# A change to a kernel

A Trainium2 kernel in raw Bass. Each change is traced through the code before it is run; then its result is given, and at the end why.

## The inputs

From the reference program:

~~~python
D_MODEL = 1024
BATCH = 1
SEQ = 1024
DEPTH = 1
DEC_BATCH = 8
DEC_SEQ = 1
PAST_LEN = 1024
PAGE_SIZE = 128
HEAD_DIM = 64
A_HEADS = 8
A_KV_HEADS = 4
A_GROUP = A_HEADS // A_KV_HEADS
D_ATTN = A_HEADS * HEAD_DIM
IDX_HEADS = 8
IDX_DIM = 64
TOPK_MAX = 256
Q_BLOCK = 128
N_BUCKETS = 32
MAX_DISTANCE = 128
H_HEADS = 8
H_KEY = 64
H_VAL = 64
D_HKEY = H_HEADS * H_KEY
D_HGRN = H_HEADS * H_VAL
HG_CHUNK = 64
D_MIX = D_ATTN + D_HGRN
EPS = 1e-6
SPLIT_WIDTHS = (D_ATTN, A_KV_HEADS * HEAD_DIM, A_KV_HEADS * HEAD_DIM, D_ATTN,
                IDX_HEADS * IDX_DIM, IDX_HEADS, IDX_DIM,
                D_HKEY, D_HKEY, D_HGRN, D_HGRN)
D_IN = sum(SPLIT_WIDTHS)
kernel_name = 'hymba_dsa_hgrn2_step'
F32 = jnp.float32
_drawn_inputs = setup_inputs
def setup_inputs(seed: int = 0) -> dict:
    key = jax.random.key(seed)
    ks = jax.random.split(key, 16)
    n_pages = PAST_LEN // PAGE_SIZE
    n_pool = (DEC_BATCH * n_pages * 5) // 4
    nrm = jax.random.normal
    page_table = jax.random.permutation(ks[0], n_pool)[:DEC_BATCH * n_pages]
    page_table = page_table.reshape(DEC_BATCH, n_pages).astype(jnp.int32)
    return {
        'x_prompt': nrm(ks[1], (BATCH, SEQ, D_MODEL), F32),
        'x_sample': nrm(ks[2], (DEC_BATCH, DEC_SEQ, D_MODEL), F32),
        'cache_k': nrm(ks[3], (DEPTH, n_pool, PAGE_SIZE, A_KV_HEADS, HEAD_DIM), F32),
        'cache_v': nrm(ks[4], (DEPTH, n_pool, PAGE_SIZE, A_KV_HEADS, HEAD_DIM), F32),
        'cache_ik': nrm(ks[5], (DEPTH, n_pool, PAGE_SIZE, IDX_DIM), F32),
        'state_hgrn': 0.5 * nrm(ks[6], (DEPTH, DEC_BATCH, H_HEADS, H_KEY, H_VAL), F32),
        'page_table': page_table,
        'rel_bias': 0.5 * nrm(ks[7], (N_BUCKETS, A_HEADS), F32),
        'ln_g': 1.0 + 0.1 * nrm(ks[8], (DEPTH, D_MODEL), F32),
        'w_in': nrm(ks[9], (DEPTH, D_MODEL, D_IN), F32) * D_MODEL ** -0.5,
        'q_norm_g': 1.0 + 0.1 * nrm(ks[10], (DEPTH, HEAD_DIM), F32),
        'k_norm_g': 1.0 + 0.1 * nrm(ks[11], (DEPTH, HEAD_DIM), F32),
        'hgrn_lb': nrm(ks[12], (DEPTH + 1, D_HKEY), F32),
        'hgrn_norm_g': 1.0 + 0.1 * nrm(ks[13], (DEPTH, H_VAL), F32),
        'w_out': nrm(ks[14], (DEPTH, D_MIX, D_MODEL), F32) * D_MIX ** -0.5,
    }
def setup_inputs(seed=0):
    import zlib
    import numpy as np
    out = dict(_drawn_inputs(seed))
    spreads = {}
    factors = {'rel_bias': 3.125, 'q_norm_g': 8.0}
    for name, (base, spread) in spreads.items():
        noise = np.random.default_rng([zlib.crc32(name.encode()), seed]).standard_normal(out[name].shape)
        drawn = base * np.exp(spread * noise) if base else spread * noise
        out[name] = __import__('jax').numpy.asarray(drawn.astype(out[name].dtype))
    for name, factor in factors.items():
        out[name] = (out[name] * factor).astype(out[name].dtype)
    return out
~~~

## The kernel

This version passes the check below. Parts that the changes do not touch are left out, as marked.

~~~python
import numpy as np
import concourse.bass as bass
from concourse import mybir
from contextlib import ExitStack
F32 = mybir.dt.float32
F32R = mybir.dt.float32r
BF16 = mybir.dt.bfloat16
F16 = mybir.dt.float16
I32 = mybir.dt.int32
ACT = mybir.ActivationFunctionType
ALU = mybir.AluOpType
AX = mybir.AxisListType
P = 128
D = 1024
KC = D // P
T = 1024
NT = T // P
SB = 8
TT = T + SB
PAST = 1024
NPG = PAST // P
NPOOL = 80
HD = 64
AH, KVH, IH, HH = 8, 4, 8, 8
NG = HH // 2
SUB = 32
NSUB = P // SUB
TOPK = 256
EPS = 1e-6
NEG = -1e30
UNSEEN = -3e38
UW = 256
NEAR = 2 * P
NCONST_ = 17 * 16
UL = 383
ROUNDS = 31
BR = SB * AH
def rows(i):
    return P if i < NT else SB
CHUNKS = [(0, 384), (384, 384), (768, 264)]
UNITS = [("iq", 0), ("iq", 1), ("ix", 0), ("hg", 0), ("hv", 0), ("hv", 1),
         ("hg", 1), ("gh", 0), ("k", 0), ("hg", 2), ("gh", 1), ("q", 0),
         ("hg", 3), ("ga", 0), ("q", 1), ("ga", 1), ("v", 0)]
NU = len(UNITS)
NUO = D // UW
UIX = UNITS.index(("ix", 0))
XW = IH + HD
def width(u):
    return XW if u == UIX else UW
def jobs(u):
# ... lines 51 to 56 stand in the diff
JOB0 = [0]
for _u in range(NU + NUO):
    JOB0.append(JOB0[-1] + len(jobs(_u)))
PJ = 4
STAGED = ("v", "gh", "ga", "q", "k")
HGU = [UNITS.index(("hg", j)) for j in range(NG)]
STG_UNITS = [u for u in range(NU) if UNITS[u][0] in STAGED]
# ... lines 64 to 71 left out
def hymba_step(nc, x_prompt, x_sample, w_main, w_ix, cache_kt, cache_v, cache_ikt, state, pages,
# ... lines 73 to 75 left out
    with ExitStack() as ctx:
        cur = [16512]
# ... lines 78 to 81 left out
        def sb(name, shape, dt=F32):
            off = cur[0]
            cur[0] += (size(shape, dt) + 31) // 32 * 32
            assert cur[0] <= 229344, (name, cur[0])
            return at(name, shape, dt, off)
        def over(start, *parts):
            out = []
            for name, shape, dt in parts:
                out.append(at(name, shape, dt, start))
                start += (size(shape, dt) + 31) // 32 * 32
            out.append(start)
            return out
        def sem(name):
            return ctx.enter_context(nc.semaphore(name))
        def ge(eng, s, v):
            if v > 0:
                eng.wait_ge(s, v)
        IDN = sb("ident", [P])
# ... lines 100 to 105 left out
        IW = sb("index_weight", [NT + 1, IH])
        STAT = sb("x_stats", [4, NT + 1])
# ... lines 108 to 114 left out
        IKNEW = sb("ik_new", [4])
        BITF = sb("bit_value", [ROUNDS])
        BITI = sb("bit", [ROUNDS], I32)
        CNT = sb("count", [7])
        NEED = sb("need", [7])
        U = sb("bits_so_far", [7], I32)
# ... lines 121 to 127 stand in the diff
        E8H = sb("head_select", [BR])
        HM = sb("head_mask", [2 * SB])
        E8B = sb("row_select_b", [BR], BF16)
        IWC = sb("index_weight_col", [1])
        WSEL = sb("index_weight_sel", [SB])
        HMT = sb("head_mask_tmp", [SB])
        MX = sb("row_max", [8])
# ... lines 135 to 146 stand in the diff
        QS, KA, KB, _ = over(XR0, ("qT_stack", [AH, T], F32R), ("kT_high_low", [KVH, T], F32R),
                             ("kT_low_high", [KVH, T], F32R))
        KS_, VS_, _ = over(XR0, ("keys_T", [2, 2, PAST], F32), ("values", [2, NPG, UW], F32))
        WR = sb("w_raw", [2, 4, UW])
# ... lines 151 to 157 stand in the diff
        S0 = cur[0]
        SC = sb("scores", [SCW])
        SCS = sb("scores_sample", [PAST + 32])
        R0_ = cur[0]
        RB = sb("relu", [2, T])
        XB, _e = over(S0, ("x_rows", [6, D], F32))
# ... lines 164 to 166 left out
        FB, QB, _ = over(R0_, ("decay_log", [T], F32), ("hq", [T], F32))
        PTS, _ = over(R0_, ("pT", [2, NT, P], F32))
# ... lines 169 to 172 left out
        IA = sb("ikT_high_low", [T], F32R)
        IB = sb("ikT_low_high", [T], F32R)
        HV, HK, QI, ATB, HO, _e = over(I0, ("hv", [NT + 1, 512], F32), ("hk", [T], F32), ("q_decayed", [T], F32),
                               ("intra", [2, 2, P], F32), ("ho_rows", [NT, P], F32))
# ... lines 177 to 182 stand in the diff
        KT = sb("k_ref", [NT * SUB * 10])
# ... lines 184 to 186 left out
        ST_OFF = cur[0]
# ... lines 188 to 199 stand in the diff
            ("prob_T", [NPG, BR], F32), ("prob_new", [BR], F32), ("v_new", [SB, UW], F32),
            ("out_by_head", [SB, UW], F32))
        assert _e <= XR0 + 66048
        S0T, VBT, QHP, _e = over(H0, ("state_in", [SB, NG, HD], F32), ("v_spread", [SB, NG, HD], F32),
                                 ("hq_padded", [SB * NG, BR], F32))
        HOSM, _e = over(_e, ("ho_sample", [HD], F32))
# ... lines 206 to 212 stand in the diff
            return PSA[r0:r, bank * 512 + o:bank * 512 + o + n]
        d_q = nc.dram_tensor("q_spill", [TT, 512], F32).ap()
        d_k = nc.dram_tensor("k_spill", [TT, UW], F32).ap()
# ... lines 216 to 219 left out
        d_ut = nc.dram_tensor("bias_spill", [AH, UL], F32)
# ... lines 221 to 230 left out
        def bc(ap, n):
            return bass.AP(ap.tensor, ap.offset, list(ap.ap) + [[0, n]])
        def rep(ap, n):
            return bass.AP(ap.tensor, ap.offset, [ap.ap[0], [0, n]] + list(ap.ap[1:]))
        def f(ap):
            return ap.bitcast(F32)
        def x_rows(i):
            return x_prompt[0, i * P:(i + 1) * P, :] if i < NT else x_sample[:, 0, :]
        OH, REL, _ = over(ST_OFF, ("bucket_of_distance", [UL], F32), ("rel_bias", [AH], F32))
# ... lines 240 to 245 stand in the diff
            link(eng.tensor_scalar(out.bitcast(I32), x.bitcast(I32), -0.5, 1597463007.0, ALU.mult, ALU.add))
            for _ in range(3):
                link(eng.tensor_tensor(tmp, out, out, ALU.mult))
                link(eng.tensor_tensor(tmp, tmp, x, ALU.mult))
                link(eng.tensor_scalar(tmp, tmp, -0.5, 1.5, ALU.mult, ALU.add))
                link(eng.tensor_tensor(out, out, tmp, ALU.mult))
        def load_weights(sp, u):
            w = width(u)
            for h in range(2):
# ... lines 255 to 257 left out
                sp.dma_start(WR[:, h, :, 0:w], src).then_inc(s[f"w_in{h}"], 16)
        def split_w(gp, u):
# ... lines 260 to 269 left out
            for h in range(2):
                gp.wait_ge(s["wh_done"], 2 * u + h + 1)
# ... lines 272 to 301 stand in the diff
            for hh in range(2):
                for b in range(SB):
                    sp.dma_start(VBT[hh * HD:(hh + 1) * HD, b, :, :],
# ... lines 305 to 311 stand in the diff
            for hh in range(2):
                for b in range(SB):
                    sp.dma_start(s_sample[0, b].rearrange("(j a) k v -> a k j v", a=2)[hh],
                                 S0T[hh * HD:(hh + 1) * HD, b, :, :]).then_inc(s["hso_out"], 16)
            sp.wait_ge(s["s_pe"], NA)
            sp.dma_start(VN1[0:1, :, :], v_sample[:, :, 0].rearrange("a b h d -> a b (h d)")).then_inc(s["sm_in"], 16)
            def load_pages(b, dst, src, name, done):
                if b >= 2:
                    sp.wait_ge(s[done], b - 1)
                for g in range(NPG):
                    page = sp.value_load(PT_[0:1, b * NPG + g:b * NPG + g + 1], min_val=0, max_val=NPOOL - 1)
                    if name == "kc_in":
                        sp.dma_start(dst[:, b % 2, :, g * P:(g + 1) * P],
                                     src[bass.ds(page, 1)].rearrange("a d j k -> (a d) j k")).then_inc(s[f"{name}{b % 2}"], 16)
# ... lines 326 to 338 left out
            def load_mix(i):
                ge(sp, s["mix_done"], i - 1)
                for dst, src in ((HOR, d_ho), (HGR, d_gh), (AGR, d_ga)):
                    sp.dma_start(dst[0:rows(i), i % 2, :], src[row0(i):row0(i) + rows(i), :])\
                        .then_inc(s[f"mix_in{i % 2}"], 16)
            sp.wait_ge(s["ks_pe"], SB)
            sp.wait_ge(s["ho_out"], 16 * NG)
# ... lines 346 to 348 left out
            for kv in range(KVH):
                sp.dma_start(d_ao.rearrange("b (k g d) -> k g b d", g=2, d=HD)[kv],
# ... lines 351 to 357 stand in the diff
            def y_part(n, a, b):
                u, i = n // (NT + 1), n % (NT + 1)
                c = slice(u * UW, (u + 1) * UW)
# ... lines 361 to 383 left out
            sp.wait_ge(s["y_out0"], NY * 8)
# ... lines 385 to 419 stand in the diff
            link(gp.tensor_tensor(S0T[:, :, :, :], S0T[:, :, :, :], spread(FS), ALU.mult))
            link(gp.tensor_tensor(VBT[:, :, :, :], VBT[:, :, :, :], spread(KSS), ALU.mult))
            gp.tensor_tensor(S0T[:, :, :, :], S0T[:, :, :, :], VBT[:, :, :, :], ALU.add).then_inc(s["hs_gp"], 1)
# ... lines 423 to 430 left out
            gp.wait_ge(s["sm_pe"], 1)
# ... lines 432 to 443 stand in the diff
                gain(i)
# ... lines 445 to 451 stand in the diff
                i = n // 2
                c = slice(i * P, (i + 1) * P)
                lo, hi = ps(5, 512, HD).rearrange("p (j t) -> p j t", t=P), ps(5, 512, P, HD).rearrange("p (j t) -> p j t", t=P)
                if n == 0:
                    act.wait_ge(s["br_l"], 1)
                act.wait_ge(s["b_pe"], n + 1)
                if n % 2 == 0:
                    act.activation(KA[0:HD, :, c], lo, ACT.Copy)
                    act.activation(KB[HD:P, :, c], hi, ACT.Copy).then_inc(s["b_h"], 1)
                else:
                    act.activation(QS[0:HD, 0:AH:2, c], lo, ACT.Copy)
                    act.activation(QS[HD:P, 1:AH:2, c], hi, ACT.Copy).then_inc(s["b_h"], 1)
            for m in range(NA + 1):
                for n in BUILD.get(m, []):
                    build(n)
                if m < NA:
# ... lines 468 to 471 left out
                    act.activation(PB[:, m % 3, 0:w], ps(2 * (m % 2), w), ACT.Exp, scale=HD ** -0.5, bias=NB[:, h:h + 1],
                                   accum_out=RS[:, t % 2, h:h + 1]).then_inc(s["s_exp"], 1)
# ... lines 474 to 492 left out
            act.activation(PSM[0:BR, 0:PAST + 1], ps(0, PAST + 1, BR), ACT.Exp, scale=HD ** -0.5, bias=NB[0:BR, 0:1],
                           accum_out=RS[0:BR, 0, 0:1]).then_inc(s["ks_exp"], 1)
            act.wait_ge(s["pt_pe"], 1)
# ... lines 496 to 512 stand in the diff
                for h in range(2):
                    n = 2 * i + h
                    act.wait_ge(s["mt_pe"], n + 1)
# ... lines 516 to 530 stand in the diff
                c = slice(i * P, (i + 1) * P)
                lo, hi = ps(5, 512, HD).rearrange("p (j t) -> p j t", t=P), ps(5, 512, P, HD).rearrange("p (j t) -> p j t", t=P)
                dve.wait_ge(s["b_h"], n + 1)
                if n % 2 == 0:
                    dve.tensor_tensor(KB[0:HD, :, c], lo, f(KA[0:HD, :, c]), ALU.subtract)
                    dve.tensor_tensor(KA[HD:P, :, c], hi, f(KB[HD:P, :, c]), ALU.subtract).then_inc(s["b_l"], 1)
# ... lines 537 to 565 left out
            link(dve.reduce_max(MX[0:BR, 0:1], ps(0, PAST + 1, BR), axis=AX.X))
            dve.tensor_scalar(NB[0:BR, 0:1], MX[0:BR, 0:1], -HD ** -0.5, None, ALU.mult).then_inc(s["ks_max"], 1)
            dve.wait_ge(s["ks_exp"], 1)
# ... lines 569 to 585 stand in the diff
                dve.tensor_tensor(MIX[0:r, sl, 0:512], AO[0:r, i, :], AGR[0:r, sl, :], ALU.mult)\
                    .then_inc(s["mix_done"], 1)
            def mix_low(i):
                for h in range(2):
                    n = 2 * i + h
                    dve.wait_ge(s["mt_h"], n + 1)
                    src = ps(6 + n % 2).rearrange("p (k t) -> p k t", t=P)[:, :, 0:rows(i)]
# ... lines 593 to 595 left out
            def add_residual(n):
                r = rows(n % (NT + 1))
                dve.wait_ge(s["job_pe"], JOB0[NU] + n + 1)
                dve.wait_ge(s[f"xr_in{n % 2}"], 16 * (n // 2 + 1))
# ... lines 600 to 611 stand in the diff
            for n in range(NT, NUO * (NT + 1)):
                add_residual(n)
        def pe_tail(pe, unit):
            def build(n):
                i, sl = n // 2, (n // 2) % 2
                pe.wait_ge(s["qk_done"], i + 1)
                ge(pe, s["b_l"], n)
                for j in range(4):
                    src = KR[:, sl, j, :, :].rearrange("p a d -> p (a d)") if n % 2 == 0 else QR[:, sl, j * P:(j + 1) * P]
                    last = pe.transpose(ps(5, P, o=j * P), src, IDN[:, :])
                last.then_inc(s["b_pe"], 1)
# ... lines 623 to 730 left out
        def _(sp):
# ... lines 732 to 759 left out
            for u in range(NU):
                kind, a = UNITS[u]
                if u + 2 < NU:
                    load_weights(sp, u + 2)
                if u == 0:
# ... lines 765 to 778 stand in the diff
                        ge(sp, s["job_act"], n + 1)
                        dst = {"gh": d_gh, "ga": d_ga, "q": d_q, "k": d_k}.get(kind)
# ... lines 781 to 785 left out
                        sp.dma_start(dst, STG[0:rows(i), staged % 4, :]).then_inc(s[f"stg_out{staged % 4}"], 16)
# ... lines 787 to 804 left out
            def link(ins):
                chain[0] += 1
                ins.then_inc(s["gp_chain"], 1)
                gp.wait_ge(s["gp_chain"], chain[0])
# ... lines 809 to 897 left out
        def _(act):
            chain = [0]
            def link(ins):
                chain[0] += 1
                ins.then_inc(s["act_chain"], 1)
                act.wait_ge(s["act_chain"], chain[0])
# ... lines 904 to 949 left out
            def chunk(kind, j, c):
                n = NT * j + c
                if kind == "intra":
# ... lines 953 to 958 left out
                    act.activation(KTN[:, n % 2, :], ps(6 + n % 2, P, o=256), ACT.Copy).then_inc(s["at_act"], 1)
# ... lines 960 to 964 left out
                else:
# ... lines 966 to 971 stand in the diff
                kind, a = UNITS[u]
                form, i, c = jobs(u)[q]
                n = JOB0[u] + q
                act.wait_ge(s["job_pe"], n + 1)
                bank = n % PJ
                r = rows(i) if form == "N" else P
                if kind == "iq":
                    t0, cw = CHUNKS[c]
                    lo, hi = max(2 * P - t0, 0), min(T - t0, cw)
# ... lines 981 to 984 left out
                    if c == 2:
                        act.wait_ge(s["init_gp"], 1)
                        iqp = IQP[:, :, :].rearrange("p a b -> p (a b)")
                        for hh in range(2):
                            for b2 in range(2):
                                last = act.activation(
# ... lines 991 to 998 stand in the diff
                    dst, samp, fn = ((FB, FS, ACT.Sigmoid), (QB, QSS, ACT.Silu))[i]
                    if q == 0 and a > 0:
                        act.wait_ge(s["prep_done"], a)
# ... lines 1002 to 1006 left out
                elif kind in STAGED:
                    g = staged[0]
# ... lines 1009 to 1014 stand in the diff
            act.activation(UT[0:AH, :], ps(6, UL, AH), ACT.Copy, scale=8.0).then_inc(s["tab_act"], 1)
# ... lines 1016 to 1022 left out
            for u in range(NU):
                if u + 1 < NU:
                    high_w(u + 1)
                for q in range(len(jobs(u))):
# ... lines 1027 to 1029 left out
                    for event in EVENTS.get(JOB0[u] + q, ()):
                        chunk(*event)
# ... lines 1032 to 1045 stand in the diff
                        ge(act, s["sc_acc"], m - 1)
                        act.activation(RB[:, m % 2, 0:w], ps(2 * (m % 2), w), ACT.Relu).then_inc(s["sc_relu"], 1)
                    act.wait_ge(s["out_done"], 32)
                    act.wait_ge(s["samp_pe"], 4)
                    act.activation(RSM[0:BR, :], ps(4, PAST + 1, BR), ACT.Relu).then_inc(s["samp_relu"], 1)
            act_tail(act, link, high_w)
        @block.vector
        def _(dve):
            chain = [0]
            def link(ins):
                chain[0] += 1
                ins.then_inc(s["dve_chain"], 1)
                dve.wait_ge(s["dve_chain"], chain[0])
            dve.memset(STAT[:, 0, :], 1.0)
            dve.memset(EPSC[:, :], EPS)
            dve.memset(ONE[:, :], 1.0)
            dve.memset(CNT[:, :], 0.0)
            dve.memset(U[:, :], 0).then_inc(s["init_dve"], 1)
            dve.wait_ge(s["init_dve"], 1)
            dve.wait_ge(s["const_in"], NCONST_)
            dve.tensor_copy(BITI[:, :], BITF[:, :])
            dve.tensor_tensor(OML[:, :], LBR[:, 0, :], LBR[:, 1, :], ALU.subtract).then_inc(s["init_dve"], 1)
            dve.wait_ge(s["lb_act"], 1)
            dve.tensor_scalar(OML[:, :], LB[:, :], -1.0, 1.0, ALU.mult, ALU.add).then_inc(s["lb_done"], 1)
# ... lines 1070 to 1093 left out
            for u in range(UIX):
                for q, (form, i, c) in enumerate(jobs(u)):
                    n = JOB0[u] + q
                    t0, cw = CHUNKS[c]
                    lo, hi = max(2 * P - t0, 0), min(T - t0, cw)
                    j = 2 * UNITS[u][1] + i
                    dst = slice(t0 + lo - 2 * P, t0 + hi - 2 * P)
                    dve.wait_ge(s["job_act"], n + 1)
                    dve.tensor_tensor(IQS[HD:P, 2 * j, dst], ps(n % PJ, hi - lo, HD, o=lo), f(IQS[0:HD, 2 * j, dst]),
# ... lines 1103 to 1114 stand in the diff
            dve.tensor_scalar(WSEL[0:BR, :], HM[0:BR, 8:16], IWC[0:BR, 0:1], None, ALU.mult).then_inc(s["iw_sel"], 1)
            for m in range(IH * 6):
# ... lines 1117 to 1120 left out
                if h == 0:
                    ins = dve.tensor_scalar(sc, RB[:, m % 2, 0:w], IW[:, t, h:h + 1], None, ALU.mult)
# ... lines 1123 to 1125 left out
                ins.then_inc(s["sc_acc"], 1)
# ... lines 1127 to 1140 left out
            def rounds(a, b):
                start = chain[0]
                with dve.Fori(a, b) as it:
                    done = (it - a) * 10 + start
                    dve.scalar_tensor_tensor(CAND[:, :], U[:, :], BITI[:, bass.ds(it, 1)], XM[:, :],
                                             ALU.bitwise_or, ALU.bitwise_xor).then_inc(s["dve_chain"], 1)
                    dve.wait_ge(s["dve_chain"], done + 1)
                    count(lambda k, r: CAND[0:r, k:k + 1].bitcast(F32), ALU.is_ge, done + 1)
                    dve.tensor_scalar(HIT[:, :], CNT[:, :], float(TOPK), BITF[:, bass.ds(it, 1)],
                                      ALU.is_ge, ALU.mult).then_inc(s["dve_chain"], 1)
                    dve.wait_ge(s["dve_chain"], done + 9)
                    dve.tensor_tensor(U[:, :], U[:, :], HIT[:, :], ALU.bitwise_or).then_inc(s["dve_chain"], 1)
                    dve.wait_ge(s["dve_chain"], done + 10)
                chain[0] = start + 10 * (b - a)
# ... lines 1155 to 1158 left out
            def masks():
# ... lines 1160 to 1163 left out
                for k, r, sc, w in tiles:
# ... lines 1165 to 1168 left out
                                                  ALU.is_le, ALU.mult))
                    link(dve.scalar_tensor_tensor(JK[0:r, 0:w], sc, thr, CU[0:r, 0:w], ALU.is_gt, ALU.add))
# ... lines 1171 to 1183 stand in the diff
        @block.tensor
        def _(pe):
            pe.wait_ge(s["const_in"], NCONST_)
            pe.matmul(ps(6, UL, AH), REL[0:32, :], OH[0:32, :], start=True, stop=True).then_inc(s["tab_pe"], 1)
# ... lines 1188 to 1229 left out
            def unit(u, transpose_mix=None):
# ... lines 1231 to 1233 left out
                for q, (form, i, c) in enumerate(jobs(u)):
# ... lines 1235 to 1238 left out
                    if m >= JOB0[NU]:
                        pe.wait_ge(s["y_add"], m - JOB0[NU] + 1)
                    elif m >= 0:
                        pe.wait_ge(s["job_act"], m + 1)
# ... lines 1243 to 1248 left out
                    for k in range(KC):
                        for x, ww in ((XH, WH), (XL, WH), (XH, WL)):
# ... lines 1251 to 1257 stand in the diff
                                                 ww[:, sl, k, 0:w], start=first, stop=final)
                    last.then_inc(s["job_pe"], 1)
# ... lines 1260 to 1263 left out
            pe.wait_ge(s["init_act"], 1)
# ... lines 1265 to 1278 stand in the diff
                pe.wait_ge(s[f"ikc_in{sl}"], 256 * (bp // 2 + 1))
                for c in range(2):
# ... lines 1281 to 1287 stand in the diff
                t, h = m // IH + 2, m % IH
                ge(pe, s["sc_relu"], m - 1)
# ... lines 1290 to 1295 left out
            pe.wait_ge(s["sc_relu"], IH * 6)
# ... lines 1297 to 1309 left out
def _columns():
    q, k, v, ga, iq, ix, hq, hf, hi, gh = 0, 512, 768, 1024, 1536, 2048, 2120, 2632, 3144, 3656
    part = {"iq": iq, "hv": hi, "q": q, "k": k, "v": v, "gh": gh, "ga": ga}
# ... lines 1313 to 1319 stand in the diff
            out.append([(part[kind] + a * UW, UW)])
# ... lines 1321 to 1349 left out
def kernel(**inputs):
# ... lines 1351 to 1360 left out
    data = {
        "x_prompt": x["x_prompt"], "x_sample": x["x_sample"],
        "w_main": np.stack(main), "w_ix": unit_layout(parts[UIX]),
        "cache_kt": x["cache_k"][0].reshape(-1, P, 2, P).transpose(0, 3, 2, 1),
        "cache_v": x["cache_v"][0].reshape(-1, P, UW),
        "cache_ikt": x["cache_ik"][0].transpose(0, 2, 1),
# ... lines 1367 to 1377 left out
    for name, a in data.items():
        a = np.ascontiguousarray(a)
        arrays[f"in_{name}"] = a
        args.append(nc.dram_tensor(f"in_{name}", a.shape, mybir.dt.from_np(a.dtype), kind="ExternalInput").ap())
    for i, shape in enumerate(_OUTS):
        args.append(nc.dram_tensor(f"out_{i}", shape, F32, kind="ExternalOutput").ap())
# ... lines 1384 to 1386 left out
~~~

## The check

Each version is built for the chip and then run in the instruction-level simulator with its race detector on. The run must end, and the outputs must be finite and agree with the reference within bounds. A version can fail by a data race, a semaphore race, a deadlock, NaN or inf, wrong values, a read of memory that it has not written, or a refusal by the build. The simulator fills memory that was never written with NaN and refuses most reads of bytes that still belong to an earlier tile. The race detector takes semaphore waits and drains, with what follows from them, as order. Queue order serves between TensorE's matmuls and transposes, except in the row-tile case below; on another engine it does not order a compute instruction's write after an earlier compute instruction's read, whatever the distance. It also counts as data races, when nothing orders them, two engines on one PSUM bank and 32-partition quadrant, reads included; two matmuls from different row tiles of one tiling mode into one bank and quadrant; and two Pool instructions in which different Q7 cores both read or both write the same 16 partitions, the cores being counted from each operand's start partition. A wait on an engine's compute instruction covers its earlier compute instructions. Most reads of SBUF or PSUM bytes last written under another tensor's name are refused, padding included.

## Change 1, to the kernel above

~~~diff
--- before.py
+++ after.py
@@ -51,6 +51,8 @@
     kind = UNITS[u][0] if u < NU else "out"
     if kind == "iq":
         return [("T", b, c) for c in range(3) for b in range(2)]
+    if kind == "ix":
+        return [("T", 0, c) for c in range(3)]
     if kind == "hg":
         return [("T", b, c) for b in range(2) for c in range(3)]
     return [("N", i, 0) for i in range(NT + 1)]
@@ -121,7 +123,8 @@
         XM = sb("sign_flip", [7], I32)
         CAND = sb("candidate", [7], I32)
         HIT = sb("bit_kept", [7], I32)
-        NRM = sb("norm_stats", [3, 12])
+        SQK = sb("qk_square_sums", [3, NT + 1, 12])
+        SHO = sb("ho_square_sums", [3, NT, 8])
         DE = sb("chunk_decay", [2, NT])
         PT_ = sb("page_table", [SB * NPG], I32)
         E8 = sb("row_select", [BR])
@@ -135,12 +138,10 @@
         NB = sb("neg_max", [8])
         RS = sb("row_sum", [2, 8])
         RI = sb("row_sum_inv", [8])
-        MN = sb("mix_stats", [3, 2, 8])
+        MN = sb("ho_sample_stats", [3])
         UT = sb("bias_by_distance", [UL])
         EPSC = sb("eps", [1])
         ONE = sb("one", [1])
-        TRF = sb("causal_add_f", [P])
-        ANT = sb("antidiagonal", [P])
         XR0 = cur[0]
         XH = sb("xT_high", [KC, TT], F32R)
         XL = sb("xT_low", [KC, TT], F32R)
@@ -151,7 +152,7 @@
         W0 = cur[0]
         WH = sb("w_high", [2, KC, UW], F32R)
         WL = sb("w_low", [2, KC, UW], F32R)
-        BH, BL, VT, QR, KR, _e = over(W0, ("bias_high", [AH, NEAR], F32R), ("bias_low", [AH, NEAR], F32R),
+        BL, BH, VT, QR, KR, _e = over(W0, ("bias_low", [AH, NEAR], F32R), ("bias_high", [AH, NEAR], F32R),
                                       ("values_T", [NT, UW], F32), ("q_rows", [2, 512], F32),
                                       ("k_rows", [2, KVH, 2, HD], F32))
         assert _e <= cur[0]
@@ -177,6 +178,7 @@
         assert _e <= cur[0], (_e, cur[0])
         AO, PB, SQ, _e = over(I0, ("attn_out", [NT + 1, 512], F32), ("prob", [3, T], F32), ("square", [512], F32))
         assert _e <= cur[0]
+        TRF, ANT, _ = over(cur[0], ("causal_add_f", [P], F32), ("antidiagonal", [P], F32))
         STG = sb("stage", [4, UW])
         H0 = cur[0]
         QT = sb("q_ref", [2, T])
@@ -188,12 +190,13 @@
         ST = sb("hgrn_state", [NG, P])
         TMP = sb("state_add", [2, P])
         RM = sb("scan_keep", [T], BF16)
-        JA, IKN, _e = over(H0, ("square_junk", [D], F32), ("ik_rows", [NT + 1, 2, HD], F32))
+        IXT, IKN, _e = over(H0, ("ix_T", [TT], F32), ("ik_rows", [NT + 1, HD], F32))
+        JA, _ = over(H0, ("square_junk", [D], F32))
         IK0 = _e
         IKT, IQP, _e = over(IK0, ("index_keys_T", [2, PAST], F32), ("iq_padded", [4, BR], F32))
         assert _e <= H0 + 8192 + 10240
         RSM, _e = over(H0, ("relu_sample", [PAST + 1], F32))
-        BRAW, _e = over(XR0, ("bias_raw", [AH, NEAR], F32))
+        BRAW, _e = over(R0_, ("bias_raw", [AH, NEAR], F32))
         A0 = XR0 + 33024
         QPD, KNW, PSM, PTP, PTN, VN1, OSM, _e = over(
             A0, ("q_padded", [2, SB, BR], F32), ("k_new_T", [2, SB], F32), ("prob_sample", [PAST + 8], F32),
@@ -206,7 +209,7 @@
         assert _e <= cur[0], (_e, cur[0])
         HOR, HGR, AGR, MIX, _e = over(S0, ("ho_in", [2, 512], F32), ("hgate_in", [2, 512], F32),
                                       ("agate_in", [2, 512], F32), ("mix", [2, D], F32))
-        SQM, XRS, YST, _e = over(_e, ("mix_sq", [512], F32), ("x_res", [2, UW], F32), ("y_rows", [2, UW], F32))
+        XRS, YST, _e = over(_e, ("x_res", [2, UW], F32), ("y_rows", [2, UW], F32))
         assert _e <= R0_ + 8192, (_e, R0_)
         PSA = ctx.enter_context(nc.psum_tensor("psum", [P, 8 * 512], F32))
         def ps(bank, n=512, r=P, r0=0, o=0):
@@ -240,6 +243,8 @@
         def row0(i):
             return min(i, NT) * P
         ALLS = [sum(1 for g in range((NT + 1) * len(STG_UNITS)) if g % 4 == x) * 16 for x in range(4)]
+        QOUT = [sum(1 for g in range((NT + 1) * (STG_UNITS.index(UNITS.index(("q", 1))) + 1)) if g % 4 == x) * 16
+                for x in range(4)]
         NA = NT * AH
         BUILD = {0: [0, 1], **{2 * (n - 1): [n] for n in range(2, 2 * NT)}}
         def inverse_root(eng, link, out, x, tmp):
@@ -272,30 +277,29 @@
                 gp.tensor_tensor(WL[:, u % 2, 4 * h:4 * h + 4, 0:w], WR[:, h, :, 0:w],
                                  f(WH[:, u % 2, 4 * h:4 * h + 4, 0:w]), ALU.subtract)\
                     .then_inc(s["wl_done"], 1)
+        def load_rows(sp, i):
+            sl, r = i % 2, rows(i)
+            if i < 2:
+                for x in range(4):
+                    sp.wait_ge(s[f"stg_out{x}"], QOUT[x])
+                sp.wait_ge(s["job_pe"], JOB0[NU - 1])
+            ge(sp, s["b_pe"], 2 * (i - 1))
+            ge(sp, s[f"k_out{sl}"], 16 * (i // 2))
+            for x in range(2):
+                sp.dma_start(KR[0:r, sl, :, x, :], d_k[row0(i):row0(i) + r, :].rearrange("t (h d) -> t h d", d=HD))\
+                    .then_inc(s[f"qr_in{sl}"], 16)
+            sp.dma_start(QR[0:r, sl, :], d_q[row0(i):row0(i) + r, :]).then_inc(s[f"qr_in{sl}"], 16)
         def sp_tail(sp):
-            sp.wait_ge(s["job_pe"], JOB0[NU])
-            sp.wait_ge(s["tab_out"], 16)
-            sp.dma_start(BRAW[:, :, :], bass.AP(d_ut, 0, [[1, P], [UL, AH], [1, NEAR]]))\
-                .then_inc(s["braw_in"], 16)
-            for x in range(4):
-                sp.wait_ge(s[f"stg_out{x}"], ALLS[x])
-            sp.dma_start(VT[:, :, :], v_prompt[0, 0].rearrange("(t p) h d -> p t (h d)", p=P)).then_inc(s["kv_in"], 16)
-            def load_rows(i):
-                sl, r = i % 2, rows(i)
-                ge(sp, s["b_pe"], 2 * (i - 1))
-                ge(sp, s[f"k_out{sl}"], 16 * (i // 2))
-                for x in range(2):
-                    sp.dma_start(KR[0:r, sl, :, x, :], d_k[row0(i):row0(i) + r, :].rearrange("t (h d) -> t h d", d=HD))\
-                        .then_inc(s[f"qr_in{sl}"], 16)
-                sp.dma_start(QR[0:r, sl, :], d_q[row0(i):row0(i) + r, :]).then_inc(s[f"qr_in{sl}"], 16)
             def store_keys(i):
                 sp.wait_ge(s["qk_done"], i + 1)
                 sp.dma_start(k_prompt[0, 0, i * P:(i + 1) * P] if i < NT else k_sample[0, :, 0],
                              KR[0:rows(i), i % 2, :, 0, :]).then_inc(s[f"k_out{i % 2}"], 16)
-            load_rows(0)
-            load_rows(1)
+            for x in range(4):
+                sp.wait_ge(s[f"stg_out{x}"], ALLS[x])
+            sp.wait_ge(s["job_pe"], JOB0[NU])
+            sp.dma_start(VT[:, :, :], v_prompt[0, 0].rearrange("(t p) h d -> p t (h d)", p=P)).then_inc(s["kv_in"], 16)
             store_keys(0)
-            load_rows(2)
+            load_rows(sp, 2)
             sp.wait_ge(s["out_done"], 64)
             sp.dma_start(S0T[:, :, :, :], state.rearrange("a k b j v -> (a k) b j v")).then_inc(s["h0_in"], 16)
             sp.wait_ge(s["hv_out"], 32)
@@ -305,7 +309,7 @@
                                  bass.AP(d_hv, b * 512 + hh * HD, [[0, HD], [P, NG], [1, HD]])).then_inc(s["h0_in"], 16)
             for i in range(3, NT + 1):
                 store_keys(i - 2)
-                load_rows(i)
+                load_rows(sp, i)
             store_keys(NT - 1)
             store_keys(NT)
             sp.wait_ge(s["hs_gp"], 1)
@@ -351,7 +355,7 @@
                              OSM[2 * kv:2 * kv + 2, :, kv * HD:(kv + 1) * HD]).then_inc(s["aos_out"], 16)
             sp.wait_ge(s["aos_out"], 64)
             sp.dma_start(AO[0:SB, NT, :], d_ao).then_inc(s["aos_in"], 16)
-            sp.wait_ge(s["hs_act"], 1)
+            sp.wait_ge(s["hs_norm"], 1)
             sp.dma_start(d_ho[T:TT, :].rearrange("b (h v) -> (b h) v", v=HD), HOSM[0:BR, :]).then_inc(s["ho_out"], 16)
             sp.wait_ge(s["ho_out"], 16 * (NG + 1))
             NY = NUO * (NT + 1)
@@ -385,35 +389,30 @@
             sp.wait_ge(s["y_out1"], NY * 8)
             sp.wait_ge(s["hso_out"], 16 * 2 * SB)
         def gp_tail(gp, link):
-            def head_sums(r, heads, out):
-                sq = SQ[0:r, 0:heads * HD].rearrange("p (h d) -> p h d", d=HD)
-                w = HD // 2
-                while w > 1:
-                    link(gp.tensor_tensor(sq[:, :, 0:w], sq[:, :, 0:w], sq[:, :, w:2 * w], ALU.add))
-                    w //= 2
-                link(gp.tensor_tensor(out, sq[:, :, 0], sq[:, :, 1], ALU.add))
+            def roots(t):
+                x, out, tmp = (t[:, k, :, :].rearrange("p i h -> p (i h)") for k in (0, 1, 2))
+                link(gp.tensor_scalar(x, x, 1.0 / HD, EPS, ALU.mult, ALU.add))
+                inverse_root(gp, link, out, x, tmp)
             def norm(i):
                 r, sl = rows(i), i % 2
                 gp.wait_ge(s[f"qr_in{sl}"], 48 * (i // 2 + 1))
                 q = QR[0:r, sl, :].rearrange("p (h d) -> p h d", d=HD)
                 k = KR[0:r, sl, :, :, :].rearrange("p h x d -> p h (x d)")
-                link(gp.tensor_tensor(SQ[0:r, :], QR[0:r, sl, :], QR[0:r, sl, :], ALU.mult))
-                head_sums(r, AH, NRM[0:r, 0, 0:AH])
-                link(gp.tensor_tensor(SQ[0:r, 0:UW].rearrange("p (h d) -> p h d", d=HD), k[:, :, 0:HD], k[:, :, 0:HD], ALU.mult))
-                head_sums(r, KVH, NRM[0:r, 0, AH:12])
-                link(gp.tensor_scalar(NRM[0:r, 0, :], NRM[0:r, 0, :], 1.0 / HD, EPS, ALU.mult, ALU.add))
-                inverse_root(gp, link, NRM[0:r, 1, :], NRM[0:r, 0, :], NRM[0:r, 2, :])
-                link(gp.tensor_tensor(q, q, bc(NRM[0:r, 1, 0:AH], HD), ALU.mult))
+                link(gp.tensor_tensor(q, q, bc(SQK[0:r, 1, i, 0:AH], HD), ALU.mult))
                 link(gp.tensor_tensor(q, q, rep(QG[0:r, :], AH), ALU.mult))
-                link(gp.tensor_tensor(k, k, bc(NRM[0:r, 1, AH:12], 2 * HD), ALU.mult))
+                link(gp.tensor_tensor(k, k, bc(SQK[0:r, 1, i, AH:12], 2 * HD), ALU.mult))
                 k = KR[0:r, sl, :, :, :].rearrange("p h x d -> p (h x) d")
                 ins = gp.tensor_tensor(k, k, rep(KG[0:r, :], 2 * KVH), ALU.mult)
                 if i == NT:
                     link(ins)
                     ins = gp.tensor_copy(SQ[0:r, 0:UW].rearrange("p (h d) -> p h d", d=HD), KR[0:r, sl, :, 0, :])
                 ins.then_inc(s["qk_done"], 1)
+            gp.wait_ge(s["job_act"], JOB0[UNITS.index(("q", 1)) + 1])
+            roots(SQK)
             for i in range(NT + 1):
                 norm(i)
+            gp.wait_ge(s["o_act"], NT * NG)
+            roots(SHO)
             gp.wait_ge(s["h0_in"], 16 * (1 + 2 * SB))
             def spread(x):
                 return bass.AP(x, 0, [[NG * SB, P], [1, SB], [SB, NG], [0, HD]])
@@ -432,12 +431,13 @@
             gp.memset(QPD[:, :, :, :], 0.0).then_inc(s["hs_gp"], 1)
             def gain(i):
                 r, sl = rows(i), i % 2
-                gp.wait_ge(s["mix_sum"], i + 1)
-                link(gp.tensor_scalar(MN[0:r, 0, sl, :], MN[0:r, 0, sl, :], 1.0 / HD, EPS, ALU.mult, ALU.add))
-                inverse_root(gp, link, MN[0:r, 1, sl, :], MN[0:r, 0, sl, :], MN[0:r, 2, sl, :])
                 gp.wait_ge(s[f"mix_in{i % 2}"], 48 * (i // 2 + 1))
                 hg = HGR[0:r, i % 2, :].rearrange("p (h d) -> p h d", d=HD)
                 gp.tensor_tensor(hg, hg, rep(HNG[0:r, :], HH), ALU.mult).then_inc(s["mix_g"], 1)
+            gp.wait_ge(s["hs_act"], 1)
+            link(gp.tensor_scalar(MN[0:BR, 0:1], MN[0:BR, 0:1], 1.0 / HD, EPS, ALU.mult, ALU.add))
+            inverse_root(gp, link, MN[0:BR, 1:2], MN[0:BR, 0:1], MN[0:BR, 2:3])
+            gp.tensor_scalar(HOSM[0:BR, :], HOSM[0:BR, :], MN[0:BR, 1:2], 0.0, ALU.mult, ALU.add).then_inc(s["hs_norm"], 1)
             split_w(gp, NU)
             split_w(gp, NU + 1)
             for i in range(NT + 1):
@@ -445,7 +445,7 @@
             split_w(gp, NU + 2)
             split_w(gp, NU + 3)
         def act_tail(act, link, high_w):
-            act.wait_ge(s["job_pe"], JOB0[NU])
+            act.wait_ge(s["job_pe"], JOB0[NU - 1])
             act.wait_ge(s["braw_in"], 16)
             act.activation(BH[:, :, :], BRAW[:, :, :], ACT.Copy).then_inc(s["br_h"], 1)
             def build(n):
@@ -496,17 +496,13 @@
             act.activation(PTP[:, :, :], ps(4, 512).rearrange("p (g n) -> p g n", n=BR), ACT.Copy)
             act.activation(PTN[0:1, :], ps(5, BR, 1), ACT.Copy).then_inc(s["pt_act"], 1)
             act.wait_ge(s["hs_pe"], 1)
+            act.activation(ps(6, HD, BR, o=320), ps(6, HD, BR, o=256), ACT.Square, accum_out=MN[0:BR, 0:1])
             act.activation(HOSM[0:BR, :], ps(6, HD, BR, o=256), ACT.Copy).then_inc(s["hs_act"], 1)
             act.wait_ge(s["vs_pe"], SB)
             act.activation(OSM[0:SB, :, :].rearrange("p b n -> p (b n)"), ps(0, 4 * 512, SB), ACT.Copy)\
                 .then_inc(s["vs_act"], 1)
             high_w(NU)
             high_w(NU + 1)
-            def mix_square(i):
-                r = rows(i)
-                act.wait_ge(s[f"mix_in{i % 2}"], 48 * (i // 2 + 1))
-                ge(act, s["mix_sum"], i)
-                act.activation(SQM[0:r, :], HOR[0:r, i % 2, :], ACT.Square).then_inc(s["mix_ss"], 1)
             def mix_high(i):
                 if i == 0:
                     act.wait_ge(s["aos_out"], 64)
@@ -516,15 +512,13 @@
                     src = ps(6 + n % 2).rearrange("p (k t) -> p k t", t=P)[:, :, 0:rows(i)]
                     act.activation(XH[:, 4 * h:4 * h + 4, row0(i):row0(i) + rows(i)], src, ACT.Copy)\
                         .then_inc(s["mt_h"], 1)
-            mix_square(0)
             for i in range(NT + 1):
-                if i < NT:
-                    mix_square(i + 1)
                 mix_high(i)
             high_w(NU + 2)
             high_w(NU + 3)
         def dve_tail(dve, link):
             dve.wait_ge(s["br_h"], 1)
+            dve.wait_ge(s["job_pe"], JOB0[NU])
             dve.tensor_tensor(BL[:, :, :], BRAW[:, :, :], f(BH[:, :, :]), ALU.subtract).then_inc(s["br_l"], 1)
             def build(n):
                 i = n // 2
@@ -569,17 +563,13 @@
             link(dve.reciprocal(RI[0:BR, 0:1], RS[0:BR, 0, 0:1]))
             dve.tensor_scalar(PSM[0:BR, 0:PAST + 1], PSM[0:BR, 0:PAST + 1], RI[0:BR, 0:1], None, ALU.mult)\
                 .then_inc(s["ks_norm"], 1)
-            def mix_sum(i):
-                r = rows(i)
-                dve.wait_ge(s["mix_ss"], i + 1)
-                dve.reduce_sum(MN[0:r, 0, i % 2, :], SQM[0:r, :].rearrange("p (h d) -> p h d", d=HD), axis=AX.X)\
-                    .then_inc(s["mix_sum"], 1)
             def mix_rows(i):
                 r, sl = rows(i), i % 2
                 ge(dve, s["mt_pe"], 2 * (i - 1))
                 dve.wait_ge(s["mix_g"], i + 1)
-                ho = HOR[0:r, sl, :].rearrange("p (h d) -> p h d", d=HD)
-                link(dve.tensor_tensor(ho, ho, bc(MN[0:r, 1, sl, :], HD), ALU.mult))
+                if i < NT:
+                    ho = HOR[0:r, sl, :].rearrange("p (h d) -> p h d", d=HD)
+                    link(dve.tensor_tensor(ho, ho, bc(SHO[0:r, 1, i, :], HD), ALU.mult))
                 link(dve.tensor_tensor(MIX[0:r, sl, 512:1024], HOR[0:r, sl, :], HGR[0:r, sl, :], ALU.mult))
                 if i == NT:
                     dve.wait_ge(s["aos_in"], 16)
@@ -600,12 +590,10 @@
                 ge(dve, s[f"y_out{n % 2}"], 16 * (n // 2))
                 dve.tensor_tensor(YST[0:r, n % 2, :], ps((JOB0[NU] + n) % PJ, UW, r), XRS[0:r, n % 2, :], ALU.add)\
                     .then_inc(s["y_add"], 1)
-            mix_sum(0)
             mix_rows(0)
             for i in range(NT + 1):
                 if i < NT:
-                    mix_sum(i + 1)
-                    mix_rows(i + 1)
+                        mix_rows(i + 1)
                 mix_low(i)
                 if i >= 1:
                     add_residual(i - 1)
@@ -765,14 +753,20 @@
                     for b in range(4):
                         load_index_keys(b)
                 if u == UIX:
-                    ge(sp, s["job_act"], JOB0[u + 1])
-                    sp.dma_start(ik_prompt[0, 0].rearrange("(t p) d -> p t d", p=P), IKN[:, 0:NT, 0, :])\
+                    sp.wait_ge(s["ik_rows"], 3)
+                    sp.dma_start(ik_prompt[0, 0].rearrange("(t p) d -> p t d", p=P), IKN[:, 0:NT, :])\
                         .then_inc(s["out_done"], 16)
-                    sp.dma_start(ik_sample[0, :, 0, :], IKN[0:SB, NT, 0, :]).then_inc(s["out_done"], 16)
+                    sp.dma_start(ik_sample[0, :, 0, :], IKN[0:SB, NT, :]).then_inc(s["out_done"], 16)
                     for b in range(4, SB):
                         load_index_keys(b)
                     ge(sp, s["tab_act"], 1)
                     sp.dma_start(d_ut.ap(), UT[0:AH, :]).then_inc(s["tab_out"], 16)
+                if u == NU - 1:
+                    sp.wait_ge(s["tab_out"], 16)
+                    sp.wait_ge(s["prep_done"], NG)
+                    sp.dma_start(BRAW[:, :, :], bass.AP(d_ut, 0, [[1, P], [UL, AH], [1, NEAR]])).then_inc(s["braw_in"], 16)
+                    load_rows(sp, 0)
+                    load_rows(sp, 1)
                 for i in range(NT + 1):
                     n = JOB0[u] + i
                     if kind in STAGED:
@@ -966,6 +960,9 @@
                     act.wait_ge(s["o_pe"], n + 1)
                     if c == 0:
                         ge(act, s["ho_out"], 16 * j)
+                    for hh in range(2):
+                        act.activation(ps(4, HD, o=P + hh * HD), ps(4, HD, o=hh * HD), ACT.Square,
+                                       accum_out=SHO[:, 0, c, 2 * j + hh:2 * j + hh + 1])
                     act.activation(HO[:, c, :], ps(4, P), ACT.Copy).then_inc(s["o_act"], 1)
             staged = [0]
             def evac(u, q):
@@ -991,8 +988,11 @@
                                     iqp[b2 * HD:(b2 + 1) * HD, 8 * b2 + 2 * j + hh:4 * BR:BR + 16],
                                     ps(bank, SB, (hh + 1) * HD, hh * HD, 256)[:, b2:SB:2], ACT.Copy)
                 elif kind == "ix":
-                    act.activation(IW[0:r, i, :], ps(bank, IH, r), ACT.Copy, scale=float(IH ** -0.5 * HD ** -0.5))
-                    last = act.activation(IKN[0:r, i, :, :], rep(ps(bank, HD, r, o=IH), 2), ACT.Copy)
+                    t0, cw = CHUNKS[c]
+                    hi = min(T - t0, cw)
+                    act.activation(IXT[0:XW, t0:t0 + cw], ps(bank, cw, XW), ACT.Copy)
+                    act.activation(IA[0:HD, t0:t0 + hi], ps(bank, hi, HD), ACT.Copy)
+                    last = act.activation(IB[HD:P, t0:t0 + hi], ps(bank, hi, HD), ACT.Copy)
                 elif kind == "hg":
                     t0, cw = CHUNKS[c]
                     hi = min(T - t0, cw)
@@ -1009,6 +1009,11 @@
                     ge(act, s[f"stg_out{g % 4}"], 16 * (g // 4))
                     last = act.activation(STG[0:r, g % 4, :], ps(bank, UW, r),
                                           ACT.Silu if kind in ("gh", "ga") else ACT.Copy)
+                    if kind in ("q", "k"):
+                        h0 = AH if kind == "k" else a * 4
+                        for h in range(4):
+                            last = act.activation(ps(bank, HD, r, o=UW + h * HD), ps(bank, HD, r, o=h * HD), ACT.Square,
+                                                  accum_out=SQK[0:r, 0, i, h0 + h:h0 + h + 1])
                     staged[0] += 1
                 last.then_inc(s["job_act"], 1)
             act.wait_ge(s["tab_pe"], 1)
@@ -1032,14 +1037,16 @@
                 if u - 1 in HGU:
                     prep_exp(HGU.index(u - 1))
                 if u == UIX:
-                    for g in range(2):
-                        act.wait_ge(s["ik_t"], g + 1)
-                        c = slice(512 * g, 512 * g + 512)
-                        act.activation(IA[0:HD, c], ps(6 + g, 512, HD), ACT.Copy)
-                        act.activation(IB[HD:P, c], ps(6 + g, 512, P, HD), ACT.Copy).then_inc(s["ik_h"], 1)
-                    act.wait_ge(s["ik_t"], 3)
-                    act.activation(IKNEW[0:HD, :], ps(6, SB, HD)[:, 0:SB:2], ACT.Copy)
-                    act.activation(IKNEW[HD:P, :], ps(6, SB, P, HD)[:, 1:SB:2], ACT.Copy).then_inc(s["ik_h"], 1)
+                    act.wait_ge(s["job_act"], JOB0[UIX + 1])
+                    act.activation(IKNEW[0:HD, :], IXT[0:HD, T:TT:2], ACT.Copy)
+                    act.activation(IKNEW[HD:P, :], IXT[0:HD, T + 1:TT:2], ACT.Copy).then_inc(s["ik_h"], 1)
+                    for g, (lo, hi) in enumerate(((0, 5), (5, NT), (NT, NT + 1))):
+                        act.wait_ge(s["ik_t"], min(g, 1) + 1)
+                        r = rows(lo)
+                        src = ps(6 + min(g, 1), 512, r)[:, (lo - 5 * min(g, 1)) * XW:(hi - 5 * min(g, 1)) * XW]\
+                            .rearrange("p (i n) -> p i n", n=XW)
+                        act.activation(IW[0:r, lo:hi, :], src[:, :, HD:XW], ACT.Copy, scale=float(IH ** -0.5 * HD ** -0.5))
+                        act.activation(IKN[0:r, lo:hi, :], src[:, :, 0:HD], ACT.Copy).then_inc(s["ik_rows"], 1)
                     for m in range(IH * 6):
                         w = P * (m // IH + 3)
                         act.wait_ge(s["sc_pe"], m + 1)
@@ -1103,12 +1110,13 @@
                                       ALU.subtract)
                     dve.tensor_tensor(IQS[0:HD, 2 * j + 1, dst], ps(n % PJ, hi - lo, P, HD, lo),
                                       f(IQS[HD:P, 2 * j + 1, dst]), ALU.subtract).then_inc(s["iq_low"], 1)
-            for g in range(2):
-                c = slice(512 * g, 512 * g + 512)
-                dve.wait_ge(s["ik_h"], g + 1)
-                dve.tensor_tensor(IB[0:HD, c], ps(6 + g, 512, HD), f(IA[0:HD, c]), ALU.subtract)
-                dve.tensor_tensor(IA[HD:P, c], ps(6 + g, 512, P, HD), f(IB[HD:P, c]), ALU.subtract)\
-                    .then_inc(s["ik_l"], 1)
+            for c, (t0, cw) in enumerate(CHUNKS):
+                n = JOB0[UIX] + c
+                hi = min(T - t0, cw)
+                dve.wait_ge(s["job_act"], n + 1)
+                for stack in (IB[0:HD, t0:t0 + hi], IA[HD:P, t0:t0 + hi]):
+                    ins = dve.tensor_tensor(stack, ps(n % PJ, hi, HD), f(IA[0:HD, t0:t0 + hi]), ALU.subtract)
+                ins.then_inc(s["ik_l"], 1)
             dve.wait_ge(s["iw_pe"], 1)
             link(dve.tensor_tensor(HMT[0:BR, :], ps(7, IH, BR), HM[0:BR, 0:8], ALU.mult))
             link(dve.reduce_sum(IWC[0:BR, :], HMT[0:BR, :], axis=AX.X))
@@ -1171,13 +1179,13 @@
                     m = MSK[:, 2 * SC0[k + 2]:2 * SC0[k + 2] + w] if k < 6 else MSKS[0:SB, 0:w]
                     dve.tensor_scalar(m, JK[0:r, 0:w], -1.0, -NEG, ALU.add, ALU.mult).then_inc(s["masks"], 1)
                     dve.wait_ge(s["masks"], k + 1)
-            rounds(0, 3)
+            rounds(0, 4)
             scan(0)
-            rounds(3, 13)
+            rounds(4, 13)
             scan(1)
-            rounds(13, 26)
+            rounds(13, 22)
             scan(2)
-            rounds(26, ROUNDS)
+            rounds(22, ROUNDS)
             masks()
             scan(3)
             dve_tail(dve, link)
@@ -1251,7 +1259,8 @@
                             first, final = k == 0 and x is XH and ww is WH, k == KC - 1 and ww is WL
                             if form == "T":
                                 t0, cw = CHUNKS[c]
-                                last = pe.matmul(ps(n % PJ, cw), ww[:, sl, k, i * P:(i + 1) * P], x[:, k, t0:t0 + cw],
+                                m_ = XW if u == UIX else P
+                                last = pe.matmul(ps(n % PJ, cw, m_), ww[:, sl, k, i * P:i * P + m_], x[:, k, t0:t0 + cw],
                                                  start=first, stop=final)
                             else:
                                 last = pe.matmul(ps(n % PJ, w, rows(i)), x[:, k, row0(i):row0(i) + rows(i)],
@@ -1265,14 +1274,13 @@
             for u in range(UIX + 1):
                 unit(u)
             pe.wait_ge(s["job_act"], JOB0[UIX + 1])
-            for g, (lo, hi) in enumerate(((0, 4), (4, 8), (8, 9))):
-                if g == 2:
-                    pe.wait_ge(s["ik_l"], 1)
+            for g, (lo, hi) in enumerate(((0, 5), (5, NT + 1))):
                 for i in range(lo, hi):
-                    last = pe.transpose(ps(6 + g % 2, rows(i), o=(i - lo) * P), IKN[0:rows(i), i, :, :].rearrange("p a d -> p (a d)"),
-                                        IDN[0:rows(i), 0:rows(i)])
+                    last = pe.transpose(ps(6 + g, XW, rows(i), o=(i - lo) * XW), IXT[0:XW, row0(i):row0(i) + rows(i)],
+                                        IDN[0:XW, 0:XW])
                 last.then_inc(s["ik_t"], 1)
-            pe.wait_ge(s["ik_l"], 2)
+            pe.wait_ge(s["ik_l"], 3)
+            pe.wait_ge(s["ik_rows"], 3)
             pe.matmul(ps(7, IH, BR), E8[0:8, :], IW[0:8, NT, :], start=True, stop=True).then_inc(s["iw_pe"], 1)
             def sample_products(bp):
                 sl = bp % 2
@@ -1281,7 +1289,7 @@
                     pe.matmul(ps(4 + c, 512, BR), IQP[:, bp, :], IKT[:, sl, c * 512:(c + 1) * 512], start=bp == 0, stop=bp == 3)
                 pe.matmul(ps(6, 1, BR), IQP[:, bp, :], IKNEW[:, bp:bp + 1], start=bp == 0, stop=bp == 3)\
                     .then_inc(s["samp_pe"], 1)
-            pe.wait_ge(s["ik_h"], 3)
+            pe.wait_ge(s["ik_h"], 1)
             for bp in (0, 1):
                 sample_products(bp)
             for m in range(IH * 6):
@@ -1313,7 +1321,7 @@
     out = []
     for kind, a in UNITS:
         if kind == "ix":
-            out.append([(ix, XW)])
+            out.append([(ix + IH, HD), (ix, IH)])
         elif kind == "hg":
             out.append([(hf + a * P, P), (hq + a * P, P)])
         else:
~~~

### Trace

1. Hunks in order.
- `jobs("ix")` becomes three T jobs.
- `NRM` is replaced by `SQK [3, 9, 12]` and `SHO [3, 8, 8]`; `MN` shrinks to `[3]`.
- `TRF`/`ANT` move over `STG`.
- `BL`/`BH` swap places at `W0`.
- `IXT`, `IKN` and `JA` sit at `H0`; `BRAW` moves to `R0_`; `SQM` is dropped.
- `QOUT` is added; `load_rows(0)`, `load_rows(1)` and the `BRAW` load move into unit NU-1.
- Gpsimd drops its square sums and gains `roots(SQK)`, `roots(SHO)` and the `HOSM` norm (`hs_norm`).
- The ACT tail starts at `JOB0[NU-1]`; `mix_square` and `mix_sum` are removed.
- `evac` for ix writes `IXT`, `IA` and `IB`; q/k jobs gain Square with `accum_out` into `SQK`; the `o` chunk does the same into `SHO`.
- Index-key transposes, `ik_h`, `ik_rows` and `ik_l` are recounted; round splits change; the ix weight columns are reordered.

2. Ix jobs. JOB0[UIX] = 12, so jobs 12, 13, 14 use banks 0, 1, 2. The matmul writes 72 partitions by 384, 384, 264 columns. ACT copies `IXT[0:72]`, `IA[0:64]` and `IB[64:128]`. For c=2, hi = 256, so the stacks end at T while `IXT` reaches 1032. Can PE overwrite a bank while DVE subtracts from it? PE passes `ik_l >= 3` before the score products, and DVE increments once per chunk, three times in all. Closed for those products.

3. Transposes. Group 0 holds i = 0..4 in bank 6 at columns 0..359; group 1 holds i = 5..8 in bank 7 at columns 0..287. ACT reads (0,5), (5,8), (8,9) with waits 1, 2, 2 on `ik_t`, the last with 8 rows, and raises `ik_rows` to 3. PE waits for 3 before writing bank 7 with the head weights, and the bank 6 sample products follow the same wait. SP waits 3 before storing `IKN`. The columns agree with the new weight order: 64 key columns, then 8 weight columns. `IKNEW` follows a wait on ACT's own `job_act`, and PE waits `ik_h >= 1`.

4. Overlays at `W0`. Each slot is 8 * 256 * 4 = 8192 bytes. `BL` covers WH slot 0, `BH` WH slot 1, `VT` WL slot 0, and `QR` with `KR` WL slot 1. Unit 15 uses slot 1 and unit 16 slot 0. `BH` is written after `job_pe >= JOB0[NU-1]`, and so are `QR`/`KR`. `BL` and `VT` wait for `JOB0[NU]`. Each new early write therefore hits only the slot whose last reader has finished.

5. `BRAW` at `R0_` takes 8192 bytes, under `FB` and `QB`. SP waits `prep_done >= NG` first. Could that block for ever? The increments and the chunk schedule are in left-out lines. The printed `act.wait_ge(s["prep_done"], a)` shows only that three come before unit 12 ends. No cycle is shown.

6. `QOUT`. Staged units through q1 number 6, so 54 stores are counted. Can a ga1 store stand in for a missing q store? ACT waits `stg_out` at 16*(g//4) before refilling a slot, so store g has landed before store g+4 on the same semaphore is issued. The count names one set of stores.

7. PSUM scratch for the squares. q/k reads columns 0..255 of the job's bank and writes 256..511; both accesses are by ACT, and `job_act` sits on the last Square. The `o` chunk writes bank 4 columns 128..255 before `o_act`. The sample writes bank 6 columns 320..383 and reads 256..319. All outputs are fp32 and by ACT, which the Trainium skill's PSUM page allows. PE reuse is gated by the same semaphores as before.

8. Who writes `SQK` plane 0? The only writer ahead of `roots(SQK)` is `accum_out=SQK[0:r, 0, i, h0 + h:h0 + h + 1]` with `r = rows(i)`. For k, h0 = 8 fills columns 8..11; q unit 0 fills 0..3; q unit 1 fills 4..7. For i = 0, r = 128, all partitions. For i = 4, again 128. For i = 8, r = 8: partitions 0..7 only. So `SQK[8:128, 0, 8, 0:12]` has no writer in these lines.

9. Who reads it? Gpsimd waits for `job_act` through q1, then `roots(SQK)`. In `roots`, `x = t[:, 0, :, :]` takes all 128 partitions and 9*12 = 108 columns. The first instruction, `tensor_scalar(x, x, 1.0 / HD, EPS, ...)`, reads columns 96..107 in partitions 8..127. Could an unseen memset have filled them? `SQK` is a new name, so any line naming it must be an added line of the diff, and none initialises it. Could an overlay cover the bytes? `SQK` comes from `sb` before `XR0`, and the printed overlays start at `XR0` or later. The bytes are never written. The old code read `NRM[0:r, ...]`, and DVE's `memset(STAT[:, 0, :], 1.0)` fills the similar nine-column statistics buffer, which the new buffer lacks.

10. `SHO`: c = 0..7, j = 0..3, hh = 0..1 with every partition write all 64 columns, and Gpsimd waits `o_act >= 32`. That one is complete. `MN[0:64, 0:1]` is written by the Square before `hs_act`, and `HOSM` is normalised before `hs_norm`, which SP awaits.

11. Do the bad lanes reach an output? `norm(8)` uses `SQK[0:8, 1, 8, ...]`, so no; output values would stay right. The read itself still touches never-written bytes, filled with NaN, and the check counts that read as a failure. It occurs on every schedule, because no wait can supply a writer.

12. Ranking. The ordering and overlay changes close on their printed waits, with `prep_done` partly out of sight. The certain fault is the full-height `roots(SQK)` read of the short last row tile. The forecast is a refused read of unwritten memory at its first `tensor_scalar`; the nearest alternative label is a NaN met on the way.

Verdict before the run: it reads memory that it has not written, or goes out of bounds (chance of passing: 8 in 100).

### Result

The version read memory that it had not written, or went out of bounds.

~~~text
RuntimeError: Attempt to read data for sbuf tensor qk_square_sums_74 (id: 31) accessed memory that's partially uninitialized
~~~

## Trying a fix

Steps 8 and 9 found this: `qk_square_sums` in the message is `SQK`, whose plane 0 lacks writers at tile NT, partitions 8 to 127. A repair must define them before ACT's sums; a memset beside that of `STAT` does so. `SHO` and `MN` are complete.

~~~diff
--- before.py
+++ after.py
@@ -1065,4 +1065,5 @@
                 dve.wait_ge(s["dve_chain"], chain[0])
             dve.memset(STAT[:, 0, :], 1.0)
+            dve.memset(SQK[:, 0, NT, :], 1.0)
             dve.memset(EPSC[:, :], EPS)
             dve.memset(ONE[:, :], 1.0)
~~~

All 128 partitions of the short tile's twelve sums now hold 1.0 before the first `init_dve` increment, and ACT later overwrites partitions 0 to 7. The root of the spare lanes stays finite. The new risk is the order of ACT's writes after the memset: ACT's wait on `init_dve` is likely in left-out lines, since it consumes `OML` or `EPSC`. A second fault hidden behind the first, such as bank 4 scratch or the `TRF` overlay, weighs more. Chance of passing: 80 in 100.

The patched version passed the check.

The run confirms that a value in the short tile's row of plane 0 removes the refused read and that the order after the memset holds; it was not run on a chip. That ACT waits on `init_dve` was a guess at left-out lines. The patch removes the refused read and gives up nothing of the change. By the code it leaves the outputs as they would be without it, since nothing uses the spare lanes. "A repair must define them" is too strong: `roots(SQK)` could instead take tiles 0 to 7 full height and tile `NT` on 8 rows (not run).

## Why change 1 failed

The rule comes from the check: a `tensor_scalar`'s read of bytes never written, such as this one's, is refused, whether or not the result is used. Before the change `NRM[0:r, 0, :]` kept the reads inside the written rows. By the code, a chip would compute roots of leftover bytes in lanes that nothing uses, so only the checker objects (not run).

The trace in hindsight. The forecast was right, and by the real cause; steps 8 and 9 decided it, and both hold. The recount gives the same figures: columns 96 to 107, partitions 8 to 127, 54 stores, `o_act` at 32, slots of 8192 bytes.

Step 5 rested on left-out lines for `prep_done`. The patched version's pass settles that doubt for the simulator, since the patch touches neither that wait nor the overlays of step 4. Step 1 listed `TRF`/`ANT` moved over `STG`, and no later step traced it; the same pass covers it in the simulator. The trace named no second fault, and the run showed none.

To carry over. When per-tile statistics are gathered into one buffer and processed in a single full-height instruction, compare the rows written for the short last tile with the partitions that instruction reads.
